# A change to a kernel

A Trainium2 kernel in raw Bass. Each change is traced through the code before it is run; then its result is given, and at the end why.

## The inputs

From the reference program:

~~~python
D_MODEL = 1024
BATCH = 1
SEQ = 256
DEPTH = 2
N_META = 16
N_MIXERS = 2
N_A_LAYERS = (DEPTH + 1) // 2
N_B_LAYERS = DEPTH // 2
DA_HEADS = 8
DA_HEAD_DIM = D_MODEL // (2 * DA_HEADS)
DA_V_DIM = 2 * DA_HEAD_DIM
Q_BLOCK = 128
SUBLN_EPS = 1e-5
RW_HEAD_DIM = 64
RW_HEADS = D_MODEL // RW_HEAD_DIM
RW_DECAY_LORA = 64
RW_AAA_LORA = 64
RW_GATE_LORA = 160
RW_N_MIX = 6
RW_LNX_EPS = 64e-5
D_FF = 2816
N_EXPERTS = 8
TOP_K = 2
D_FF_EXPERT = 3584
LN_EPS = 1e-5
DEEPNORM_ALPHA = (2.0 * DEPTH) ** 0.25
DEEPNORM_BETA = (8.0 * DEPTH) ** -0.25
N_EVEN = (DEPTH + 1) // 2
N_ODD = DEPTH // 2
MLA_HEADS = 8
MLA_Q_RANK = 384
MLA_KV_RANK = 256
MLA_NOPE = 64
MLA_ROPE = 32
MLA_V = 64
MLA_QK = MLA_NOPE + MLA_ROPE
RET_HEADS = 8
RET_DK = 64
RET_DV = 64
RET_CHUNK = 128
RET_DECAY_BASE = 5.0
GLA_HEADS = 4
GLA_DK = 128
GLA_DV = 256
GLA_GATE_RANK = 16
GLA_TAU = 16.0
GLA_CHUNK = 64
CONV_W = 3
ROPE_THETA = 10000.0
EPS = 1e-6
EVEN_OUT = MLA_HEADS * MLA_V + RET_HEADS * RET_DV
def setup_inputs(seed=0):
    out = dict(first_inputs(seed))
    for name, value in second_inputs(seed + 1).items():
        if name != "x":
            out[name + "_2"] = value
    return out
def setup_inputs(seed=0):
    import zlib
    import numpy as np
    out = dict(_drawn_inputs(seed))
    spreads = {}
    factors = {'attn_lam_k2': 5.596,
     'attn_subln_g': 2.674,
     'rw_k_k': 3.286,
     'rw_lnx_g': 3.473,
     'rw_lnx_b': 3.015,
     'mla_q_norm_2': 8.0,
     'mla_kv_norm_2': 8.0,
     'mla_q_head_norm_2': 8.0,
     'mla_k_head_norm_2': 8.0,
     'ret_out_norm_2': 18.808,
     'mix_norm_odd_2': 2.926,
     'gla_b_gate_fwd_2': 3.871,
     'gla_b_gate_bwd_2': 3.927,
     'gla_out_norm_2': 19.209,
     'ffn_conv_b_2': 13.97,
     'ffn_norm_2': 8.0}
    for name, (base, spread) in spreads.items():
        noise = np.random.default_rng([zlib.crc32(name.encode()), seed]).standard_normal(out[name].shape)
        drawn = base * np.exp(spread * noise) if base else spread * noise
        out[name] = __import__('jax').numpy.asarray(drawn.astype(out[name].dtype))
    for name, factor in factors.items():
        out[name] = (out[name] * factor).astype(out[name].dtype)
    return out
~~~

## The kernel

This version passes the check below. Parts that the changes do not touch are left out, as marked.

~~~python
import numpy as np
import concourse.bass as bass
from concourse import mybir
from contextlib import ExitStack, nullcontext
D, T0, T1, C, C0 = 1024, 272, 256, 64, 16
FF, FE, NE = 2816, 3584, 8
ALPHA = float(4.0 ** 0.25)
LAM_INIT = 0.8 - 0.6 * float(np.exp(0.0))
BW = 3072
RING = 3
SLOTS = 2
PIECE = 1024
def tiles_of(name, get, nk, cols, wide=0):
    return [(name, get, nk, c0, cw, max(cw, wide)) for c0, cw in cols]
def cuts(n, w, c0=0):
    return [(c0 + i, min(w, n - i)) for i in range(0, n, w)]
# ... lines 17 to 82 left out
def pack_stream(inp):
# ... lines 84 to 87 left out
    for b, w in blocks:
        dst = out[off:off + 128 * w].reshape(128, w)
        for (name, get, nk, c0, cw, pw), x in b:
            src = get(inp)[:, c0:c0 + cw]
# ... lines 92 to 149 left out
def consts():
# ... lines 151 to 157 left out
    c = [("ident", 128, lambda _: np.eye(128, dtype=f)),
# ... lines 159 to 175 left out
        last = np.zeros((128, T0))
# ... lines 177 to 185 left out
def scan_consts():
    f = np.float32
    s, t = (np.arange(128) % 64)[:, None], np.arange(64)[None, :]
    c = [("gm0", 2 * C, lambda _: np.concatenate([s < t[:, 0:C], s <= t[:, 0:C]], axis=1).astype(f)),
         ("gm1", 2 * C, lambda _: np.concatenate([s > t[:, 0:C], s >= t[:, 0:C]], axis=1).astype(f)),
         ("id2", 64, lambda _: (s == t).astype(f)),
# ... lines 192 to 220 left out
    def on(self, *key):
        self.n += 1
        if key:
            assert self.at.setdefault(key, self.n) == self.n, key
        return self.sem, 1
    def mark(self, *key):
        assert self.at.setdefault(key, self.n) == self.n, key
    def now(self):
        return self.sem, self.n
# ... lines 230 to 235 left out
    def wait_ge(self, *events):
        for sem, v in events:
            if v > self.past.get(id(sem), 0):
                self.eng.wait_ge(sem, v)
                self.past[id(sem)] = v
# ... lines 241 to 256 left out
        self.at, self.gone = {}, {}
# ... lines 258 to 260 left out
    def take(self, key, n=1):
        b = self.turn
        if b % n or b + n > 8:
            b = -(-b // n) * n % 8
        self.turn = (b + n) % 8
        free = [ev for k in self.held[b:b + n] if k is not None for ev in self.gone.get(k, ())]
        self.held[b:b + n] = [key] * n
        self.at[key] = b
        return b, free
# ... lines 270 to 274 left out
    high, low, slot, before = {}, {}, {}, {}
# ... lines 276 to 325 left out
def build(nc, x_d, ws_d, par_d, con_d, dis_d, scn_d, rel_d, ow_d, moe_d, pos_d, out_d):
# ... lines 327 to 330 left out
    with ctx:
# ... lines 332 to 338 left out
        par_t, con_t, pos_t = sb("par", [128, np_]), sb("con", [128, nc_]), sb("pos", [128, 8], i32)
# ... lines 340 to 342 left out
        AB = 8 * T0
# ... lines 344 to 364 left out
        ps_t = ctx.enter_context(nc.psum_tensor("ps", [128, 8, 512], fp32))
        PS = ps_t[:, :, :]
        def par(n):
            return par_t[:, pc[n][0]:pc[n][0] + pc[n][1]]
        def con(n):
            return con_t[:, cc[n][0]:cc[n][0] + cc[n][1]]
# ... lines 371 to 385 left out
        pe, dv, ac, po = (Signal(sem(f"s_{n}_done")) for n in ("pe", "dve", "act", "pool"))
        s_in = {n: sem(f"s_in_{n}") for n in ("x", "par", "con", "pos", "dis", "scn", "rel", "ow", "moe")}
        IN_X, IN_PAR, IN_CON, IN_POS, IN_DIS, IN_SCN, IN_REL, IN_OW, IN_MOE = (
            (s_in[n], 16) for n in ("x", "par", "con", "pos", "dis", "scn", "rel", "ow", "moe"))
# ... lines 390 to 394 left out
        psum = Banks()
# ... lines 396 to 454 left out
        def tr(e, out, in_):
            k = in_.shape[0]
            return e.transpose(out, in_, con("ident")[0:k, 0:k])
        def warm_pe(w, e, key, n):
            b, free = psum.take(("warm", key))
            w.wait_ge(*free, IN_CON)
            def fill(n):
                for _ in range(n):
                    e.matmul(PS[:, b, 0:256], con("o1024"), con_t[:, WARM:WARM + 256], start=True, stop=True)
# ... lines 464 to 501 left out
        def colsum_pe(w, e, key, mat, src, n, T, *begin):
            b, free = psum.take(key)
            w.wait_ge(*free, IN_CON, *begin)
            for k in range(n):
                last = e.matmul(PS[:, b, 0:T], con(mat), src[:, k, :], start=k == 0, stop=k == n - 1)
            last.then_inc(*pe.on(*key))
        def residual_pe(w, e, name, x, T, key, src, fill=None, each=0):
            def mean(k):
                w.wait_ge(dv[key, "residual", k])
                return e.matmul(PS[:, b, 0:T], con("o1024"), src[:, k, :], start=k == 0, stop=k == 7)
# ... lines 512 to 522 left out
        def layer_norm_pe(w, e, key, tmp, T):
            b, free = psum.take((key, "var"))
            w.wait_ge(*free)
            for k in range(8):
                w.wait_ge(ac[key, "square", k])
                last = e.matmul(PS[:, b, 0:T], con("o1024"), tmp[:, k, :], start=k == 0, stop=k == 7)
# ... lines 529 to 549 left out
        def layer_norm_act(w, e, key, src, dst, tmp, small, g, bb, x, *free, then=None):
# ... lines 551 to 554 left out
            e.activation(small, PS[:, psum[key, "var"], 0:small.shape[1]], ACT.Sqrt, bias=con("eps")[:, 0:1]).then_inc(*ac.on(key, "root"))
            psum.gone[key, "var"] = [ac.now()]
            for k in range(8):
                w.wait_ge(dv[key, "scaled", k - k % 2])
                e.activation(dst[:, k, :], src[:, k, :], ACT.Identity, scale=par(g)[:, k:k + 1], bias=par(bb)[:, k:k + 1]).then_inc(*ac.on(key, "out", k))
# ... lines 560 to 564 left out
        def rms_norm_pe(w, e, key, tmp, n, T, mat):
            b, free = psum.take((key, "var"))
            w.wait_ge(*free, IN_CON)
            for k in range(n):
                w.wait_ge(ac[key, "square", k])
                last = e.matmul(PS[:, b, 0:T], con(mat), tmp[:, k, :], start=k == 0, stop=k == n - 1)
# ... lines 571 to 632 left out
        def attention_pe(w, e):
# ... lines 634 to 686 left out
            for h in range(8):
                b, free = psum.take(("sub scale", h))
                w.wait_ge(*free, dv["sub scales"], IN_CON)
                e.matmul(PS[:, b, 0:T0], bc(con("ident")[0:8, h:h + 1], 128), a_small[0:8, :], start=True, stop=True).then_inc(*pe.on("sub scale", h))
# ... lines 691 to 773 left out
        def attention_act(w, e):
# ... lines 775 to 785 left out
            for h in range(8):
                e.activation(slope[:, h, :], con("ident"), ACT.Copy, scale=-2.0 ** (-1 - h)).then_inc(*ac.on())
# ... lines 788 to 875 left out
        def ffn_dve(w, e):
# ... lines 877 to 879 left out
            e.tensor_tensor(own_share, own_share, par("mu10"), SUB).then_inc(*dv.on("own share"))
# ... lines 881 to 903 left out
        Rr, Kr, KK, Vr, Yb = (at(i * AB, 8, T0) for i in range(5))
# ... lines 905 to 908 left out
        WHOLE = [(c0, C) for c0 in range(C0, T0, C)]
# ... lines 910 to 933 left out
        def project_pe(w, e):
# ... lines 935 to 937 left out
            for n, i in enumerate(tiles["rkv2"]):
# ... lines 939 to 943 left out
                last = e.matmul(PS[0:16, bs, 0:T0], con("heads64")[:, 14 - 2 * n:30 - 2 * n], XS[:, n % 2, :], start=n == 0, stop=n == 7)
# ... lines 945 to 948 left out
            for k in range(8):
                b, free = psum.take(("kk", k))
                w.wait_ge(*free, dv["kk scales"])
                for p in range(2):
                    last = e.matmul(PS[64 * p:64 * p + 64, b, 0:T0], bc(con("ident")[0:16, 2 * k + p:2 * k + p + 1], 64), ns16[0:16, :], start=True, stop=True)
# ... lines 954 to 971 left out
        def first_mix_dve(w, e, n):
            pair = (n - 2, n - 1)
            if 0 < n < 9:
                for k in pair:
                    v, m0 = XF8[:, k, :], par("mu00")[:, k:k + 1]
                    w.wait_ge(ac["own share", k])
# ... lines 978 to 987 left out
        def first_mix_act(w, e, n):
            if n < 8:
                w.wait_ge(ac["ln01", "out", n], dv["own share"])
                e.activation(XF8[:, n, :], X[:, n, :], ACT.Identity, scale=own_share[:, n:n + 1]).then_inc(*ac.on("own share", n))
# ... lines 992 to 1030 left out
        def project_act(w, e):
            first_mix_act(w, e, 8)
            w.wait_ge(*bar("ffn"))
            for m, dst in enumerate((Rr, Kr, Vr)):
# ... lines 1035 to 1051 left out
            e.activation(HA, PS[:, psum["la", 0], 0:T0], ACT.Copy).then_inc(*ac.on())
            psum.gone["la", 0] = [ac.now()]
            ac.mark("project")
        def late_act(w, e):
            for _ in range(3):
                yield
            for n, r in enumerate((128, 32)):
                w.wait_ge(pe["lg", n])
                e.activation((HG, HG2[0:32])[n], PS[0:r, psum["lg", n], 0:T0], ACT.Sigmoid).then_inc(*ac.on("lg", n))
                psum.gone["lg", n] = [ac.now()]
                yield
            yield
        def project_pool(w, e):
            w.wait_ge(*bar("ffn"))
            w.wait_ge(pe["after", "rkv2"])
            e.dma_start(scn, scn_d).then_inc(s_in["scn"], 16)
            po.mark("project")
        sc, ns = columns(scan_consts())
        scn = cut(scan_t, 8 * 8 * T0, ns)
        def sn(name):
            return scn[:, sc[name][0]:sc[name][0] + sc[name][1]]
        ka_rest, ka_rest2 = (cut(scan_t, 8 * 8 * T0 + ns + 8 * i, 8) for i in range(2))
        ring_flat = ring[:, :, :].rearrange("p a b -> p (a b)")
        class Direction:
            def __init__(self, n, t, o):
                self.BK, self.AR = cut(scan_t, n * 4 * AB, 2, 8, T0), cut(scan_t, n * 4 * AB + 2 * AB, 2, 8, T0)
                self.flat = cut(scan_t, n * 4 * AB, 4 * AB)
                self.t1, self.t2 = ([cut(t, o + (2 * hf + i) * 4 * T0, 4, T0) for hf in range(2)] for i in range(2))
                def tile(*shape):
                    nonlocal o
                    v = cut(t, o, *shape)
                    o += int(np.prod(shape))
                    return v
                self.G = tile(16, 2 * C)
                self.X, self.Y, self.T = (tile(8, 64) for _ in range(3))
                self.Z = self.T
                self.BKt = tile(8, 2, 64)
                self.NV = tile(16, 64)
                self.S = cut(scan_t, 8 * 8 * T0 + sc["w2"][0] + 512 * n, 8, 64)
                self.PC = cut(scan_t, 8 * 8 * T0 + ns + 16, 8, 5) if n == 0 else tile(8, 5)
                self.chunks = CHUNKS[n]
                self.last = len(self.chunks) - 1
                self.mask = sn(f"gm{n}")
                self.x_level, self.y_level = ("lu", "ld") if n == 0 else ("ld", "lu")
                self.x_side, self.y_side = (1, 0) if n == 0 else (0, 1)
# ... lines 1097 to 1103 stand in the diff
            return slice(64 * p + 32 * q, 64 * p + 32 * q + 32)
        def part(j, i, n=64):
            return own(j ^ (i // 4), n)
        def g_slot(i, p):
            return 8 * (i // 2 % 2) + 4 * p + 2 * (i // 4) + i % 2
        def y_slot(i, p):
            return 4 * p + i % 4
        def bank(b, i):
            return b + i // 4
        def col(i, n=64):
            return slice(64 * (i % 4), 64 * (i % 4) + n)
        def side(v, lv, s):
            m = 2 ** lv
            if len(v.shape) == 2:
                return v.rearrange("q (b s m) -> q b s m", s=2, m=m)[:, :, s, :]
            return v.rearrange("q i (b s m) -> q i b s m", s=2, m=m)[:, :, :, s, :]
        def halves(v, lv):
            return v.rearrange("q (i b m) -> q i b m", i=8, m=2 ** lv)
        def spread(v, lv):
            return v.rearrange("q x (i t) -> q (x i) t", i=4)[:, :, 0:32].rearrange("q i (b m) -> q i b m", m=2 ** lv)
        def level_mask(name, lv, s, n=8):
            m = side(sn(f"{name}{lv}").bitcast(u32), lv, s)
            return m[:, None, :, :].broadcast_to([128, n, 32 // 2 ** lv, 2 ** lv])
        def eights(b, n=64):
            return PS[:, b:b + 2, 0:256].rearrange("q x (i t) -> q x i t", i=4)[:, :, :, 0:n]
        def pairs(v):
            return v.rearrange("q (x i) t -> q x i t", x=2)
        def fours(v, lv):
            return v.rearrange("q x (i b m) -> q x i b m", i=4, m=2 ** lv)
        PREPARE, LEAD = 6, 6
        VV, va1, gate = KK, HW, Rr
        oc, nw = columns(out_weights())
        ow = cut(Kr.rearrange("p a t -> p (a t)"), 0, nw)
        BEFORE_GATES = 28
        def wo(name, k):
            return ow[:, oc[name][0] + 128 * k:oc[name][0] + 128 * k + 128]
        def streams(steps, bonus, late):
            runs = [steps(n) for n in range(2)]
            for _ in range(LEAD):
                next(late, None)
                next(runs[0])
            next(runs[1])
            for _ in range(PREPARE - 2):
                next(runs[1])
                next(runs[0])
            next(runs[1])
            runs.append(bonus())
            while runs:
                runs = [g for g in runs if next(g, "end") != "end"]
        def y_first(n, c0):
            return (c0 < 144) == (n == 0)
        def levels(cn):
            return 6 if cn == C else 4
        def window(d, j, i, c0):
            a = j * AB + i * T0 + c0
            return d.flat[:, a:a + 64]
        def scan_pe(w, e):
            w.wait_ge(ac["project"], IN_SCN)
            def steps(n):
                d = dirs[n]
                for hf in range(2):
                    for name, src in (("w2", HW), ("a2", HA)):
                        for i in range(4):
                            b, free = psum.take((name, n, hf, i))
                            w.wait_ge(*free)
                            c = 128 * (4 * hf + i)
                            e.matmul(PS[:, b, 0:T0], sn(name)[64 * n:64 * n + 64, c:c + 128], src[64 * n:64 * n + 64, :], start=True, stop=True).then_inc(
                                *pe.on(name, n, hf, i))
                        yield
                yield
                if n == 0:
                    warm_pe(w, e, "decays", 12)
                yield
                warm_pe(w, e, ("prepared", n), 10)
                w.wait_ge(dv["prepared", n, 1], IN_CON)
                for ci, (c0, cn) in enumerate(d.chunks):
                    u = (n, ci)
                    cs = slice(c0, c0 + cn)
                    for q in range(2):
                        b, free = psum.take(("G", *u, q), 2)
                        w.wait_ge(*free)
                        for i, p in HEADS:
                            if i // 2 % 2 == q:
                                x = 128 * (g_slot(i, p) % 4)
                                for j in range(2):
                                    out = PS[part(j, i), b + p, x:x + 2 * C].rearrange("s (r t) -> s r t", r=2)
                                    if cn == C:
                                        last = e.matmul(out, window(d, j, i, c0)[own(p)], d.AR[own(p), :, i, cs], start=True, stop=True)
# ... lines 1192 to 1216 stand in the diff
                        b, free = psum.take(("T", *u, lv), 2)
                        w.wait_ge(*free, dv["Y", *u, lv - 1])
                        for i, p in HEADS:
                            last = e.matmul(fours(PS[own(p, cn), b:b + 2, 0:128], lv)[:, i // 4, i % 4], d.G[part(0, i, cn), g_slot(i, p), 0:cn],
                                            side(d.Y[part(0, i, cn), y_slot(i, p), :], lv, d.y_side), start=True, stop=True)
                        last.then_inc(*pe.on("T", *u, lv))
                        yield
                        w.wait_ge(ac["T", *u, lv], dv["X", *u, lv - 1])
                        if lv < levels(cn) - 1:
                            b, free = psum.take(("Y", *u, lv), 2)
                            w.wait_ge(*free)
                            for i, p in HEADS:
                                last = e.matmul(spread(PS[part(0, i), b:b + 2, :], lv)[:, y_slot(i, p)], d.X[own(p, cn), i, :],
                                                side(d.T[own(p, cn), i, :], lv, d.y_side), start=True, stop=True)
                            last.then_inc(*pe.on("Y", *u, lv))
                        b, free = psum.take(("X", *u, lv), 2)
                        w.wait_ge(*free)
                        for i, p in HEADS:
                            for q in range(2):
                                last = e.matmul(spread(PS[quarter(p, q), b:b + 2, :], lv)[:, i], d.T[own(p, cn), i, 32 * q:32 * q + 32],
                                                side(d.X[own(p, cn), i, :], lv, d.x_side), start=True, stop=True)
                        last.then_inc(*pe.on("X", *u, lv))
                        yield
                    b, free = psum.take(("Z", *u), 2)
                    w.wait_ge(*free, ac["Vt", *u])
                    for i, p in HEADS:
                        last = e.matmul(PS[own(p, cn), bank(b, i), col(i)], d.G[part(1, i, cn), g_slot(i, p), 0:cn], d.NV[part(1, i, cn), 2 * i + p, :], start=i % 4 == 0, stop=not ci and i % 4 == 3)
                    if ci:
                        last.then_inc(*pe.on())
                        across = pe.now()
                        w.wait_ge(dv["S", n, ci - 1])
                        w.wait_ge(across)
                        for i, p in HEADS:
                            for q in range(2):
                                last = e.matmul(PS[quarter(p, q), bank(b, i), col(i)], d.AR[own(p), 0, i, c0 + 32 * q:c0 + 32 * q + 32], d.S[own(p), i, :], start=False, stop=i % 4 == 3)
                    last.then_inc(*pe.on("Z", *u))
                    yield
                    b, free = psum.take(("N", *u), 2)
                    w.wait_ge(*free, ac["Z", *u], dv["X", *u, levels(cn) - 1])
                    for i, p in HEADS:
                        last = e.matmul(PS[part(0, i), b + p, col(i)], d.X[own(p, cn), i, :], d.Z[own(p, cn), i, :], start=True, stop=True)
                    last.then_inc(*pe.on("N", *u))
                    yield
                    if ci < d.last:
                        b, free = psum.take(("S", *u), 2)
# ... lines 1262 to 1265 left out
                    if ci:
                        for i, p in STRAIGHT:
                            for q in range(2):
                                last = e.matmul(PS[quarter(p, q), bank(by, i), col(i, cn)], d.S[own(p), i, 32 * q:32 * q + 32], d.AR[own(p), 1, i, cs], start=i % 4 == 0, stop=False)
# ... lines 1270 to 1272 left out
                    if ci < d.last:
                        w.wait_ge(ac["BKt", *u])
                        for i, p in STRAIGHT:
                            last = e.matmul(PS[own(p), bank(b, i), col(i)], d.BKt[:, i, p, :], d.NV[:, 2 * i + p, :], start=i % 4 == 0, stop=i % 4 == 3)
# ... lines 1277 to 1282 left out
                    for i, p in STRAIGHT:
                        last = e.matmul(PS[own(p), bank(by, i), col(i, cn)], d.NV[:, 2 * i + p, :], d.G[:, g_slot(i, p), C:C + cn], start=not ci and i % 4 == 0, stop=i % 4 == 3)
                    last.then_inc(*pe.on("y", *u))
                    yield
            def bonus():
                for k in range(8):
                    for n in range(2):
                        b, free = psum.take(("out a", n, k))
                        w.wait_ge(*free)
                        e.matmul(PS[:, b, 0:T0], sn("a2")[64 * n:64 * n + 64, 128 * k:128 * k + 128], HA[64 * n:64 * n + 64, :], start=True, stop=True).then_inc(
# ... lines 1293 to 1299 left out
                colsum_pe(w, e, ("quad", 7), "blk", VV[:, 7:8, :], 1, T0, dv["quad", 7])
                for _ in range(BEFORE_GATES):
                    yield
                for k in range(8):
                    b, free = psum.take(("gate", k))
                    w.wait_ge(*free, IN_OW)
                    e.matmul(PS[:, b, 0:T0], wo("g2", k), HG, start=True, stop=False)
                    e.matmul(PS[:, b, 0:T0], wo("g2b", k)[0:32, :], HG2[0:32, :], start=False, stop=True).then_inc(*pe.on("rwkv gate", k))
                    yield
            streams(steps, bonus, late_pe(w, e))
            pe.mark("scan")
        lam_w = -float(np.exp(-0.5))
        def scan_act(w, e):
            w.wait_ge(IN_SCN, IN_PAR)
            def steps(n):
                d = dirs[n]
                for hf in range(2):
                    d0 = slice(4 * hf, 4 * hf + 4)
                    t1, t2 = d.t1[hf], d.t2[hf]
                    for name, dst, bias in (("w2", t1, f"w0{n}"), ("a2", t2, f"a0{n}")):
                        for i in range(4):
                            w.wait_ge(pe[name, n, hf, i])
                            e.activation(dst[:, i, :], PS[:, psum[name, n, hf, i], 0:T0], ACT.Sigmoid, bias=par(bias)[:, 4 * hf + i:4 * hf + i + 1]).then_inc(
                                *ac.on("sigmoid", name, n, hf, i))
                            psum.gone[name, n, hf, i] = [ac.now()]
                        if name == "a2":
                            w.wait_ge(ac.now(), dv["k_a rest"])
                            for i in range(4):
                                k = 4 * hf + i
                                e.activation(d.BK[:, 1, k, :], t2[:, i, :], ACT.Identity, scale=par("k_a")[:, k:k + 1], bias=ka_rest[:, k:k + 1]).then_inc(*ac.on())
                            ac.mark("key factors", n, hf)
                        yield
                for hf in range(2):
                    t1, cum = d.t1[hf], d.AR[:, 0, 4 * hf:4 * hf + 4, :]
                    w.wait_ge(dv["cumulated", n, hf])
                    e.activation(d.AR[:, 1, 4 * hf:4 * hf + 4, :], cum, ACT.Exp, scale=lam_w).then_inc(*ac.on("decay", n, hf))
                    e.activation(t1, cum, ACT.Exp, scale=-lam_w).then_inc(*ac.on("inverse decay", n, hf))
                    yield
                def identity(ci):
                    if ci <= d.last:
                        w.wait_ge(*([pe["N", n, ci - 1]] if ci else [dv["prepared", n, 1]]))
                        for v in (d.X, d.Y):
                            e.activation(v, sn("id2")[:, None, :].broadcast_to([128, 8, 64]), ACT.Copy).then_inc(*ac.on())
                        ac.mark("identity", n, ci)
# ... lines 1344 to 1360 stand in the diff
                        w.wait_ge(pe["T", *u, lv])
                        b = psum["T", *u, lv]
                        e.activation(side(d.T.rearrange("q (x i) t -> q x (i t)", x=2), lv, d.y_side), PS[:, b:b + 2, 0:128].rearrange("q x (i m) -> q x i m", m=2 ** lv), ACT.Copy).then_inc(*ac.on("T", *u, lv))
                        psum.gone["T", *u, lv] = [ac.now()]
                        yield
                        yield
                    w.wait_ge(pe["Z", *u])
                    e.activation(pairs(d.Z), eights(psum["Z", *u]), ACT.Copy).then_inc(*ac.on("Z", *u))
                    psum.gone["Z", *u] = [ac.now()]
                    yield
                    w.wait_ge(pe["N", *u])
                    b = psum["N", *u]
                    for x in range(2):
                        e.activation(d.NV[own(x), 8 * x:8 * x + 8, :].rearrange("q (i p) t -> q p i t", p=2), PS[own(x), b:b + 2, 0:256].rearrange("q p (i t) -> q p i t", i=4), ACT.Identity, scale=real[own(x)]).then_inc(*ac.on())
                    ac.mark("N", *u)
                    psum.gone["N", *u] = [ac.now()]
                    yield
                    if ci < d.last:
                        identity(ci + 1)
                        yield
                    if cn < C:
                        continue
                    if y_first(n, c0):
                        w.wait_ge(pe["y", *u])
                        e.activation(pairs(Yb[:, :, c0:c0 + cn]), eights(psum["y", *u], cn), ACT.Copy).then_inc(*ac.on("y", c0))
                        psum.gone["y", *u] = [ac.now()]
                    yield
            def bonus():
                for k in range(8):
                    for n, v in ((0, VV[:, k, :]), (1, va1)):
                        w.wait_ge(pe["out a", n, k], dv["prepared", 1, 1], *([dv["out b", k - 1]] if n and k else []))
                        e.activation(v, PS[:, psum["out a", n, k], 0:T0], ACT.Sigmoid, bias=par(f"a0{n}")[:, k:k + 1]).then_inc(*ac.on("out a", n, k))
                        psum.gone["out a", n, k] = [ac.now()]
                    yield
                    yield
                    w.wait_ge(dv["out b", k])
                    e.activation(VV[:, k, :], VV[:, k, :], ACT.Identity, scale=par("k_a")[:, k:k + 1], bias=ka_rest2[:, k:k + 1]).then_inc(*ac.on("key of out", k))
                    yield
                    yield
                for _ in range(BEFORE_GATES):
                    yield
                w.wait_ge(dv["quad", 7])
                for k in range(8):
                    yield
# ... lines 1405 to 1409 left out
        def scan_dve(w, e):
# ... lines 1411 to 1414 left out
            def steps(n):
                d = dirs[n]
                for hf in range(2):
# ... lines 1418 to 1420 left out
                    for i in range(4):
                        cum, ld = A[:, i, :], t1[:, i, :]
                        if n == 1:
                            cum, ld = cum[:, ::-1], ld[:, ::-1]
                        w.wait_ge(ac["sigmoid", "w2", n, hf, i])
                        e.tensor_tensor_scan(cum, sn(f"begin{n}"), ld, 0.0, MUL, ADD).then_inc(*dv.on())
                    dv.mark("cumulated", n, hf)
                    yield
                    w.wait_ge(ac["sigmoid", "a2", n, hf, 3])
                    e.tensor_tensor(B, KK[:, d0, :], t2, MUL).then_inc(*dv.on())
                    w.wait_ge(ac["key factors", n, hf])
                    e.tensor_tensor(K, K, Kr[:, d0, :], MUL).then_inc(*dv.on("keys", n, hf))
                    yield
                for hf in range(2):
                    d0 = slice(4 * hf, 4 * hf + 4)
                    kk, t1 = KK[:, d0, :], d.t1[hf]
                    A, R = d.AR[:, 0, d0, :], d.AR[:, 1, d0, :]
                    def split(v):
                        return v[:, :, C0:T0].rearrange("q i (c t) -> q i c t", t=C)
                    w.wait_ge(ac["decay", n, hf])
                    here, past, first = (slice(1, T0), slice(0, T0 - 1), 0) if n == 0 else (slice(0, T0 - 1), slice(1, T0), C - 1)
                    if n == 0:
                        e.tensor_copy(d.PC[:, d0, 0:1], R[:, :, C0 - 1:C0]).then_inc(*dv.on())
                    e.tensor_copy(d.PC[:, d0, 1:5], split(R)[:, :, :, C - 1 - first]).then_inc(*dv.on())
                    w.wait_ge(ac["inverse decay", n, hf])
                    e.scalar_tensor_tensor(out=A[:, :, here], in0=kk[:, :, here], scalar=-1.0, in1=R[:, :, past], op0=MUL, op1=MUL).then_inc(*dv.on())
                    w.wait_ge(dv.now())
                    e.tensor_scalar(split(A)[:, :, :, first], split(kk)[:, :, :, first], -1.0, None, MUL).then_inc(*dv.on())
                    if n == 0:
                        e.tensor_scalar(A[:, :, 0:1], kk[:, :, 0:1], -1.0, None, MUL).then_inc(*dv.on())
                    e.tensor_tensor(R, Rr[:, d0, :], R, MUL).then_inc(*dv.on())
                    B, K = d.BK[:, 0, d0, :], d.BK[:, 1, d0, :]
                    e.tensor_tensor(B, B, t1, MUL).then_inc(*dv.on())
                    e.tensor_tensor(K, K, t1, MUL).then_inc(*dv.on("prepared", n, hf))
                    yield
                for ci, (c0, cn) in enumerate(d.chunks):
                    u = (n, ci)
                    for q in range(2):
                        b = psum["G", *u, q]
                        w.wait_ge(pe["G", *u, q])
                        z = 2 * C if cn == C else cn
                        e.tensor_tensor(d.G[:, 8 * q:8 * q + 8, 0:z].rearrange("s (p k) t -> s p k t", p=2), PS[:, b:b + 2, :].rearrange("s x (i t) -> s x i t", i=4)[:, :, :, 0:z],
                                        d.mask[:, None, None, 0:z].broadcast_to([128, 2, 4, z]), MUL).then_inc(*dv.on())
                        psum.gone["G", *u, q] = [dv.now()]
                        yield
                    w.wait_ge(ac["identity", *u], dv.now(), pe["Ut", *u])
# ... lines 1467 to 1473 stand in the diff
                        for p in range(2):
                            k = g_slot(4 * x, p)
                            e.copy_predicated(d.X[own(p), 4 * x:4 * x + 4, d.x_side:cn:2].rearrange("s (q i) t -> s q i t", q=2), m[own(x)], g[own(x), :, k:k + 2, d.x_side:cn:2]).then_inc(*dv.on())
                    dv.mark("X", *u, 0)
                    yield
                    for lv in range(1, levels(cn)):
                        yield
                        if lv < levels(cn) - 1:
                            b = psum["Y", *u, lv]
                            w.wait_ge(pe["Y", *u, lv])
                            e.copy_predicated(side(d.Y, lv, d.y_side), level_mask(d.y_level, lv, d.y_side), spread(PS[:, b:b + 2, :], lv)).then_inc(*dv.on("Y", *u, lv))
                            psum.gone["Y", *u, lv] = [dv.now()]
                        w.wait_ge(pe["X", *u, lv])
                        b = psum["X", *u, lv]
                        e.copy_predicated(side(d.X, lv, d.x_side), level_mask(d.x_level, lv, d.x_side), spread(PS[:, b:b + 2, :], lv)).then_inc(*dv.on("X", *u, lv))
                        psum.gone["X", *u, lv] = [dv.now()]
                        yield
                    yield
                    yield
                    if ci < d.last:
                        b = psum["S", *u]
                        c = 1 + c0 // C if cn == C else 0
                        decay = d.PC[:, :, c:c + 1].broadcast_to([128, 8, 64])
                        w.wait_ge(pe["S", *u])
                        if ci:
                            e.tensor_tensor(pairs(d.S), pairs(d.S), eights(b), ADD).then_inc(*dv.on())
                            psum.gone["S", *u] = [dv.now()]
                            w.wait_ge(dv.now())
                            e.tensor_tensor(d.S, d.S, decay, MUL).then_inc(*dv.on("S", *u))
                        else:
                            e.tensor_tensor(pairs(d.S), eights(b), pairs(decay), MUL).then_inc(*dv.on("S", *u))
                            psum.gone["S", *u] = [dv.now()]
                        yield
                    if cn < C:
                        continue
                    if not y_first(n, c0):
                        b = psum["y", *u]
                        w.wait_ge(pe["y", *u], ac["y", c0])
                        y = Yb[:, :, c0:c0 + cn]
                        e.tensor_tensor(pairs(y), pairs(y), eights(b, cn), ADD).then_inc(*dv.on())
                        psum.gone["y", *u] = [dv.now()]
                    yield
            def quad(k):
                if k >= 0:
                    w.wait_ge(pe["quad", k])
                    e.tensor_tensor(VV[:, k, :], PS[:, psum["quad", k], 0:T0], Vr[:, k, :], MUL).then_inc(*dv.on("bonus", k))
# ... lines 1520 to 1553 left out
        def out_pe(w, e):
            w.wait_ge(*bar("scan"))
            for k in range(8):
                b, free = psum.take(("centred", k))
                w.wait_ge(*free, IN_CON)
                e.matmul(PS[:, b, 0:T1], con("centre"), Yb[:, k, C0:T0], start=True, stop=True).then_inc(*pe.on("centred", k))
            b, free = psum.take(("y var",))
            w.wait_ge(*free)
            for k in range(8):
                w.wait_ge(ac["y square", k])
                last = e.matmul(PS[0:16, b, 0:T1], con("heads64")[:, 14 - 2 * k:30 - 2 * k], SQ[:, k, 0:T1], start=k == 0, stop=k == 7)
# ... lines 1565 to 1575 left out
        def out_act(w, e):
# ... lines 1577 to 1582 left out
            e.activation(rs[0:16, 0:T1], PS[0:16, psum["y var",], 0:T1], ACT.Sqrt, bias=con("eps")[0:16, 2:3]).then_inc(*ac.on("y root"))
# ... lines 1584 to 1621 left out
        def out_pool(w, e):
            w.wait_ge(*bar("scan"))
            w.wait_ge(IN_CON)
            e.tensor_copy(heads_out[0:16], bc(con("ident")[0:16, 0:16, None], 16, 64)).then_inc(*po.on("heads out"))
# ... lines 1626 to 1635 left out
        def take(*shape):
            nonlocal moe_o
            v = cut(moe_ar, moe_o, *shape)
            moe_o += int(np.prod(shape))
            return v
        m_con = take(nm)
        iota, before, ones = (m_con[:, mc[n][0]:mc[n][0] + 128] for n in ("iota", "lt", "ones"))
# ... lines 1643 to 1736 left out
        def router_dve(w, e):
# ... lines 1738 to 1757 left out
            for j in range(2):
# ... lines 1759 to 1763 left out
                e.tensor_tensor(g2[:, j], g2[:, j], con("before").rearrange("p (e j) -> p e j", e=8), MUL).then_inc(*dv.on())
# ... lines 1765 to 1882 left out
        def few_act(w, e):
# ... lines 1884 to 1899 left out
            def kept(x):
                w.wait_ge(pf["down", NF * (x + 1) - 1], af["choice turned", x], *([pf["scattered", x - 1, 1]] if x else []))
                e.activation(OE[0].rearrange("p (n c) -> p n c", n=2), PS[:, 4:6, :], ACT.Identity, scale=gate_of[x % 2]).then_inc(*af.on("kept", x))
# ... lines 1903 to 2112 left out
        def moe_end_act(w, e):
# ... lines 2114 to 2116 left out
            e.activation(row[:, 10:11], con("o1024")[:, 0:1], ACT.Sqrt).then_inc(*ac.on())
# ... lines 2118 to 2121 left out
            e.activation(row[:, 6:8], row[:, 4:6], ACT.Sqrt, scale=1.0 / 1024, bias=con("eps")[:, 0:1]).then_inc(*ac.on("row root"))
            split_high(w, e, "after moe", pieces=(2,))
            for p in range(4):
                if p % 2 == 0:
                    w.wait_ge(pe["summed", p])
                    for d in (2 * p, 2 * p + 1):
                        src, g, b = summed(d)
                        e.activation(X2[:, d, :], src, ACT.Identity, bias=b, scale=g).then_inc(*ac.on("n_even", "input", d))
# ... lines 2130 to 2138 left out
        class Scaled:
# ... lines 2140 to 2145 left out
            def high_act(self, w, e, k, *free):
                w.wait_ge(self.input(k), IN_PAR, *free)
                e.activation(self.x.h[:, k, :], self.src[:, k, :], ACT.Identity, scale=self.gain(k)).then_inc(*ac.on("high", self.x.name, k))
# ... lines 2149 to 2160 left out
            def root_table_act(self, w, e):
                w.wait_ge(ac.now(), IN_CON)
                e.activation(spare, con("o1024")[:, 0:1], ACT.Sqrt).then_inc(*ac.on())
            def sum_pe(self, w, e):
                b, free = psum.take((self.key, "var"))
                w.wait_ge(*free, IN_CON, dv[self.key, "sum", 7])
                e.matmul(PS[:, b, 0:T], con("o1024"), self.tmp[:, 0, :], start=True, stop=True).then_inc(*pe.on(self.key, "var"))
            def scale_act(self, w, e):
                w.wait_ge(pe[self.key, "var"], IN_CON)
                e.activation(self.scale, PS[:, psum[self.key, "var"], 0:T], ACT.Sqrt, bias=con("eps")[:, 1:2]).then_inc(*ac.on(self.key, "root"))
# ... lines 2171 to 2174 left out
            def by_token_pe(self, w, e):
                b, free = psum.take((self.key, "by token"))
                w.wait_ge(*free, dv[self.key, "scale"])
                for j in range(2):
                    last = e.matmul(PS[:, b, j:j + 1], self.scale[0:1, 128 * j:128 * j + 128], con("ident")[0:1, 0:1], start=True, stop=True)
# ... lines 2180 to 2246 left out
        def even_pe(w, e):
# ... lines 2248 to 2258 left out
            for a, (norm, n, mat) in enumerate(((n_q, 3, "o384"), (n_kv, 2, "o256"))):
                for j in range(2):
                    w.wait_ge(dv["low rank squares"])
                    last = e.matmul(PS[:, b, 2 * a + j:2 * a + j + 1], norm.tmp[:, 0, 128 * j:128 * j + 128], con(mat)[:, 0:1], start=True, stop=True)
# ... lines 2263 to 2339 left out
            for k in range(4):
                w.wait_ge(ac["ret square", k])
                last = e.matmul(PS[0:8, b, 0:T], con("heads64")[:, 14 - 2 * k:22 - 2 * k], TMP[:, 4 + k, :], start=k == 0, stop=k == 3)
# ... lines 2343 to 2350 left out
        def even_act(w, e):
# ... lines 2352 to 2366 left out
            for n, i in enumerate(tiles["e_t"]):
# ... lines 2368 to 2378 left out
                e.activation(KQV[:, 1, a:a + cw], PS[:, psum["e_t", n, 1], 0:cw], ACT.Identity, scale=e_token[:, 1:2]).then_inc(*ac.on("e_t", n))
# ... lines 2380 to 2391 left out
            e.activation(lr_scale, PS[:, psum["low rank",], 0:4], ACT.Sqrt, bias=con("eps")[:, 1:2]).then_inc(*ac.on("low rank root"))
            psum.gone["low rank",] = [ac.now()]
            def head_root(a):
                m = heads[a][2]
                w.wait_ge(dv["head sums", a])
                e.activation(ss[:, 1, m:m + 2], ss[:, 0, m:m + 2], ACT.Sqrt, scale=1.0 / 96, bias=con("eps")[:, 1:2]).then_inc(*ac.on("head roots", a))
            w.wait_ge(dv["low rank scale"])
            for n, i in enumerate(tiles["uq"]):
                if n:
                    split_high(w, e, i)
                for j in range(2):
                    w.wait_ge(pe["uq", n, j])
                    e.activation(QM[:, j, 4 * n:4 * n + 4, :], PS[:, psum["uq", n, j], 0:384].rearrange("p (h c) -> p h c", h=4), ACT.Identity,
# ... lines 2405 to 2409 left out
            for n, i in enumerate(tiles["ukv"]):
                split_high(w, e, i)
                for j in range(2):
                    v, r = PS[:, psum["ukv", n, j], 0:512].rearrange("p (h c) -> p h c", h=4), lr_scale[:, 2 + j:3 + j]
                    w.wait_ge(pe["ukv", n, j])
                    e.activation(KM[:, j, 4 * n:4 * n + 4, 0:64], v[:, :, 0:64], ACT.Identity, scale=r).then_inc(*ac.on())
                    e.activation(VM[:, j, 4 * n:4 * n + 4, :], v[:, :, 64:128], ACT.Identity, scale=r).then_inc(*ac.on())
# ... lines 2417 to 2476 left out
            e.activation(e_small[0:8, :], PS[0:8, psum["ret squares",], 0:T], ACT.Sqrt, bias=con("eps")[0:8, 1:2]).then_inc(*ac.on("ret root"))
# ... lines 2478 to 2486 left out
        def even_dve(w, e):
            w.wait_ge(dv.now(), IN_POS, IN_CON)
            e.tensor_copy(posf[:, 0:2], pos_t[:, 0:2]).then_inc(*dv.on())
            def angle(i):
# ... lines 2491 to 2493 left out
                for j in range(2):
                    e.tensor_scalar(a[:, j, :], con(f"inv{hlf}"), posf[:, j:j + 1], None, MUL).then_inc(*dv.on())
# ... lines 2496 to 2663 left out
        def even_pool(w, e):
# ... lines 2665 to 2669 left out
            e.tensor_copy(head_rows[0:8], bc(con("ident")[0:8, 0:8, None], 8, 64)).then_inc(*po.on("head rows"))
# ... lines 2671 to 2676 left out
        def conv(n_):
# ... lines 2678 to 2695 left out
            def conv_act(w, e):
# ... lines 2697 to 2700 left out
                for n, i in enumerate(tiles[up]):
                    f, s = n // 2, n // 2 % 2
                    split_high(w, e, i)
                    if n % 2 == 0:
# ... lines 2705 to 2707 left out
                        e.activation(cv[s], gp[s][:, 0:256], ACT.Identity, scale=par(f"cw{n_}0")[:, f:f + 1]).then_inc(*ac.on(stage, "tap", f))
# ... lines 2709 to 2807 left out
        def odd_pe(w, e):
# ... lines 2809 to 2887 left out
            for h in range(4):
                w.wait_ge(ac["gla square", h])
                for v in range(2):
                    last = e.matmul(PS[0:4, b, 0:T], con("s256")[:, 3 - h:7 - h], g_TMP[:, 2 * h + v, :], start=h + v == 0, stop=h + v == 4)
# ... lines 2892 to 2895 left out
            for h in range(4):
                last = e.matmul(PS[:, b + h // 2, T * (h % 2):T * (h % 2) + T], bc(con("ident")[0:4, h:h + 1], 128), g_rs[0:4, :], start=True, stop=True)
# ... lines 2898 to 2901 left out
        def odd_act(w, e):
# ... lines 2903 to 2911 left out
            for n in range(2):
                for h in range(4):
                    w.wait_ge(pe["decay", n, h])
                    e.activation(LA[n][:, h, :], PS[:, psum["decay", n, h], 0:T], ACT.Identity, bias=par(("b_gf", "b_gb")[n])[:, h:h + 1]).then_inc(*ac.on())
# ... lines 2916 to 2929 left out
            def values(n):
# ... lines 2931 to 2933 left out
                e.activation(GV[:, 1, THIRDS[n]:THIRDS[n] + width(i)], PS[:, psum["o_v", n, 1], 0:width(i)], ACT.Identity, scale=g_token[:, 1:2]).then_inc(*ac.on())
# ... lines 2935 to 2978 left out
            e.activation(g_rs[0:4, :], PS[0:4, psum["gla squares",], 0:T], ACT.Sqrt, bias=con("eps")[0:4, 1:2]).then_inc(*ac.on("gla root"))
# ... lines 2980 to 2987 left out
        def odd_dve(w, e):
# ... lines 2989 to 3067 left out
            e.copy_predicated(at_, bc(con("gm1")[:, None, :], 8, 64).bitcast(u32), score[1]).then_inc(*dv.on("gla scores"))
# ... lines 3069 to 3164 left out
        def sp_program(w, e):
            e.dma_start(xt[:, :].rearrange("p (n t) -> p n t", n=8), x_d).then_inc(s_in["x"], 16)
            off = 0
            for bi, (b, n) in enumerate(blocks):
# ... lines 3169 to 3194 left out
                if bi == 1:
                    e.dma_start(con_t[:, :], con_d).then_inc(s_in["con"], 16)
# ... lines 3197 to 3248 left out
~~~

## The check

Each version is built for the chip and then run in the instruction-level simulator with its race detector on. The run must end, and the outputs must be finite and agree with the reference within bounds. A version can fail by a data race, a semaphore race, a deadlock, NaN or inf, wrong values, a read of memory that it has not written, or a refusal by the build. The simulator fills memory that was never written with NaN and refuses most reads of bytes that still belong to an earlier tile.

## Change 1, to the kernel above

~~~diff
--- before.py
+++ after.py
@@ -1097,7 +1097,6 @@
         dirs = [Direction(0, ring_flat, BW + 256), Direction(1, arena, tail_o)]
         HEADS = [(i + 4 * x, p) for i in range(4) for x in range(2) for p in range(2)]
         STRAIGHT = [(i, p) for i in range(8) for p in range(2)]
-        TILES = [i + 4 * x for i in range(4) for x in range(2)]
         def own(p, n=64):
             return slice(64 * p, 64 * p + n)
         def quarter(p, q):
@@ -1192,25 +1191,20 @@
                                     else:
                                         last = e.matmul(out[:, 0, 0:cn], window(d, j, i, c0)[own(p)], d.AR[own(p), 0, i, cs], start=True, stop=True)
                         last.then_inc(*pe.on("G", *u, q))
-                        if q == 0:
-                            b, free = psum.take(("Vt", *u))
-                            w.wait_ge(*free)
-                            for i in TILES:
-                                x = 128 * (i % 4)
-                                last = e.matmul(PS[part(1, i), b, x:x + 128], Vr[:, i, c0:c0 + 64], con("ident"), start=True, stop=True)
-                            last.then_inc(*pe.on("Vt", *u))
                         yield
                     b, free = psum.take(("Ut", *u), 2)
                     w.wait_ge(*free)
                     for i, p in HEADS:
                         last = e.matmul(PS[part(0, i, cn), b + p, col(i, cn)], d.AR[own(p), 0, i, cs], d.BK[own(p), 0, i, cs], start=True, stop=True)
                     last.then_inc(*pe.on("Ut", *u))
+                    for i, p in HEADS:
+                        last = e.matmul(PS[part(1, i), b + p, 256 + 64 * (i % 4):320 + 64 * (i % 4)], Vr[own(p), i, c0:c0 + 64], sn("id2")[own(p)], start=True, stop=True)
+                    last.then_inc(*pe.on("Vt", *u))
                     b, free = psum.take(("BKt", *u), 2)
                     w.wait_ge(*free)
                     for j in range(2):
-                        for i in TILES:
-                            x = 128 * (i % 4)
-                            last = e.matmul(PS[part(j, i), bank(b, i), x:x + 128], window(d, j, i, c0), con("ident"), start=True, stop=True)
+                        for i, p in HEADS:
+                            last = e.matmul(PS[part(j, i), b + p, 64 * i:64 * i + 64], window(d, j, i, c0)[own(p)], sn("id2")[own(p)], start=True, stop=True)
                     last.then_inc(*pe.on("BKt", *u))
                     yield
                     for lv in range(1, levels(cn)):
@@ -1344,17 +1338,17 @@
                 identity(0)
                 for ci, (c0, cn) in enumerate(d.chunks):
                     u = (n, ci)
-                    w.wait_ge(pe["Vt", *u])
                     real = sn("rows")[:, int(cn < C):int(cn < C) + 1]
-                    for x in range(2):
-                        e.activation(d.NV[own(1 - x), 8 * x:8 * x + 8, :].rearrange("q i t -> q (i t)"), PS[own(1 - x), psum["Vt", *u], :], ACT.Identity, scale=real[own(1 - x)]).then_inc(*ac.on())
-                    ac.mark("Vt", *u)
-                    psum.gone["Vt", *u] = [ac.now()]
                     yield
                     yield
+                    w.wait_ge(pe["Vt", *u])
+                    b = psum["Ut", *u]
+                    for x in range(2):
+                        e.activation(d.NV[own(1 - x), 8 * x:8 * x + 8, :].rearrange("q (i p) t -> q p i t", p=2), PS[own(1 - x), b:b + 2, 256:512].rearrange("q p (i t) -> q p i t", i=4), ACT.Identity, scale=real[own(1 - x)]).then_inc(*ac.on())
+                    ac.mark("Vt", *u)
                     w.wait_ge(pe["BKt", *u])
                     b = psum["BKt", *u]
-                    e.activation(d.BKt.rearrange("q (x i) p t -> q x (i p t)", x=2), PS[:, b:b + 2, :], ACT.Copy).then_inc(*ac.on("BKt", *u))
+                    e.activation(d.BKt.rearrange("q i p t -> q p i t"), PS[:, b:b + 2, :].rearrange("q p (i t) -> q p i t", i=8), ACT.Copy).then_inc(*ac.on("BKt", *u))
                     psum.gone["BKt", *u] = [ac.now()]
                     yield
                     for lv in range(1, levels(cn)):
@@ -1467,7 +1461,7 @@
                     b = psum["Ut", *u]
                     m = sn(f"{d.y_level}0")[:, 0:cn].bitcast(u32)
                     e.copy_predicated(pairs(d.Y[:, :, 0:cn]), m[:, None, None, :].broadcast_to([128, 2, 4, cn]), eights(b, cn)).then_inc(*dv.on("Y", *u, 0))
-                    psum.gone["Ut", *u] = [dv.now()]
+                    psum.gone["Ut", *u] = [dv.now(), ac["Vt", *u]]
                     m = sn(f"{d.x_level}0")[:, d.x_side:cn:2].bitcast(u32)[:, None, None, :].broadcast_to([128, 2, 2, cn // 2])
                     g = d.G.rearrange("s (q k) t -> s q k t", q=2)
                     for x in range(2):
~~~

### Trace

1. Hunks in order.
 - Hunk 1 drops `TILES`.
 - Hunk 2 (PE) drops the one-bank take `("Vt", *u)` and its transposes. After `pe.on("Ut", *u)`, 16 Vt matmuls now go into columns 256..511 of Ut's banks, then `pe.on("Vt", *u)`. BKt becomes 32 matmuls per head, bank `b + p`, column `64 * i`, against `sn("id2")`.
 - Hunk 3 (ACT) moves the Vt evacuation two yields later, reads `psum["Ut", *u]` columns 256:512 and drops Vt's own release. The BKt read gets a new view.
 - Hunk 4 (DVE) makes Ut's release `[dv.now(), ac["Vt", *u]]`.

2. `TILES`: the printed uses are the Vt and BKt loops, and both are rewritten with `HEADS`. Some lines are left out, but no printed use remains.

3. Is `id2` ready and right? `scan_pe` begins with `w.wait_ge(ac["project"], IN_SCN)`, and the constant is `s == t` with `s = arange(128) % 64`. So rows 0..63 and rows 64..127 each hold a 64x64 identity, and `sn("id2")[own(p)]` transposes 64 rows. The line with `IN_SCN` closes it.

4. Vt values.
 - Trip i=0, p=0: stationary `Vr[0:64, 0, c0:c0+64]`, output partitions `part(1, 0)` = 64..127, bank b, columns 256..319.
 - Trip i=4, p=1: rows 64..127 of `Vr`, partitions 0..63, bank b+1, columns 256..319.
 - Trip i=7, p=1: partitions 0..63, bank b+1, columns 448..511.
 - ACT with x=0 reads partitions 64..127, both banks, as `q p i t`, into `NV[own(1), 0:8]` seen as `(i p)`. Slot 2i+p gets bank p, column block i. With x=1, slot 8+2(i%4)+p gets the same layout from partitions 0..63.
 The later reader uses `d.NV[part(1, i, cn), 2 * i + p, :]`, so the indices agree.

5. BKt values. For j=0, i=0, p=0: partitions 0..63, bank b, columns 0..63. For j=0, i=5, p=1: partitions 64..127, bank b+1, columns 320..383. For j=1, i=7, p=1: partitions 0..63, bank b+1, columns 448..511. Both partition halves of both banks are filled over j=0,1. ACT reads `[128, 2, 8, 64]` as `q p i t` and writes `d.BKt` viewed as `q p i t`, so `BKt[:, i, p, :]` is bank p, block i. Values hold, and each operand has one partition dim and at most three free dims.

6. Do row tiles meet in one bank? Vt's stationary starts at row 64p and its output is bank b+p, and BKt has the same pairing. Ut before it also has rows `own(p)` and bank `b + p`. So row tile 0 only writes bank b and row tile 1 only bank b+1. The expression `b + p` closes the hazard of two TensorE row tiles in one bank.

7. Written bits: each Vt matmul has `start=True` and clears the bits of its bank and quadrants, Ut's columns included. The Trainium skill's PSUM page says that only bits are cleared and data stays, and no Ut group is still accumulating, since each Ut matmul is `start=True, stop=True`. Ut's values survive.

8. Bank rotation and deadlock. Before, a chunk took G 2, Vt 1, G 2, Ut 2, BKt 2; from an even turn the single take forces one skipped bank. Now the takes are 2, 2, 2, 2. Ut's banks are released by DVE's level-0 copy and by `ac["Vt", *u]`. ACT marks Vt just before its wait on `pe["BKt", *u]`; PE issues Vt before BKt in the same step. `ac["Vt", *u]` is still marked, for Z's wait `*free, ac["Vt", *u]`. N of the previous chunk, which reads and writes `NV`, precedes in ACT order. Fewer banks are taken and no release moves past the PE work it depends on. No cycle is seen in the printed lines.

9. NV overwritten early? ACT's Vt for chunk ci+1 writes `NV` halves that the previous chunk's y and S matmuls read. PE issues those before Ut and Vt of ci+1, and ACT waits on `pe["Vt", *u]`, a matmul increment. The PSUM page says matmuls complete in program order, so the old reads are over. Previously the wait was on the earlier Vt; the new one is later still.

10. Stale Ut rows for cn=16: Ut writes partitions 0..15 or 64..79 only, while DVE reads all 128 in columns up to 207. The w2 and a2 matmuls (`PS[:, b, 0:T0]`, 272 columns) pass over all eight banks before, so the bytes are written; the predicate decides use.

11. Who touches Ut's two banks at once? PE order is 16 Ut matmuls, `last.then_inc(*pe.on("Ut", *u))`, then 16 Vt matmuls into banks b and b+1, then `pe.on("Vt", *u)`. DVE's wait is `w.wait_ge(ac["identity", *u], dv.now(), pe["Ut", *u])`, then `copy_predicated(..., eights(b, cn))`, which reads partitions 0..127 of banks b and b+1, columns 0..255. Is anything in that wait later than Vt?
 - `pe["Ut", *u]` is the count just before Vt's first matmul completes.
 - `ac["identity", *u]` follows `pe["N", n, ci - 1]` or `prepared`, both before this chunk's Ut.
 - - `dv.now()` is DVE's own newest increment, and ACT's Vt read is not awaited here.
 So with n=0, ci=0 the DVE read may start while Vt for i=0, p=0 writes partitions 64..127 of bank b. Bytes are disjoint, but bank and quadrants are the same.

12. Is that pair covered by something else? The PSUM page states that a TensorE write and a VectorE access to one bank x 32-partition quadrant collide even at disjoint columns, without arbitration; it asks for semaphores by bank, not by address. Step 6's pairing does not help, because DVE reads both banks over all partitions. The new release `[dv.now(), ac["Vt", *u]]` orders only the next owner of the bank.

13. A second pair: ACT waits `pe["Vt", *u]` and reads columns 256:512 of the same banks, and DVE's Ut read has no order against it either way. The page counts reads against reads of two engines as a collision too. In the old code Vt had its own bank by `psum.take(("Vt", *u))`, so neither pair existed.

14. Weighing. Values, shapes, operands, releases and deadlock close. What stays open is the unordered sharing of Ut's banks: PE's Vt writes against DVE's Ut read first, then ACT's Vt read against DVE's. Nothing in the printed lines orders them, on every one of the nine chunks. Whether it is met depends on the detector treating same-bank, different-column accesses as conflicts, which the check's wording on bank conflicts suggests. The forecast is a data race by PSUM bank, with a real chance of passing if only overlapping bytes count.

Verdict before the run: it fails with a data race (chance of passing: 42 in 100).

### Result

The version failed with a data race.

~~~text
PsumBankConflict: PSUM bank conflict (core 0): DVE READ(ps) and the earlier Activation READ(ps) both use PSUM bank 4, partitions 0-31, and nothing orders them: the earlier instruction is Activation instruction #452 and engine DVE is only synchronized with Activation instructions through #450.
Prior Instruction I-46185 : ACT Activation out=[dt.float32@ring_set+8448:[[9216, 64], [64, 2], [128, 4], [1, 64]]] in=[dt.float32@ps_set+2304:[[4096, 64], [512, 2], [1, 256]], 0, dt.float32@scan_t_set+17729:[[21440, 64], [1, 1]], 0] func=ActivationFunctionType.Identity  update:S[s_act_done]++1
Current Instruction I-38110 : DVE CopyPredicated wait:S[s_pe_done]>=250 out=[dt.float32@ring_set+5888:[[9216, 128], [64, 8], [1, 16]]] in=[dt.uint32@scan_t_set+17800:[[21440, 128], [0, 2], [0, 4], [1, 16]], dt.float32@ps_set+2048:[[4096, 128], [512, 2], [64, 4], [1, 16]]]  update:S[s_dve_done]++1
~~~

## Trying a fix

Step 13 found it: Activation #452 is the x=1 read of bank 4 from column 256, and the DVE CopyPredicated, synchronized only through #450, reads Ut there. Waiting for ac["Vt", *u] before that copy also closes step 11's PE-write pair, because ACT waits for pe["Vt", *u].

~~~diff
--- before.py
+++ after.py
@@ -1458,5 +1458,5 @@
                         psum.gone["G", *u, q] = [dv.now()]
                         yield
-                    w.wait_ge(ac["identity", *u], dv.now(), pe["Ut", *u])
+                    w.wait_ge(ac["identity", *u], ac["Vt", *u], dv.now(), pe["Ut", *u])
                     b = psum["Ut", *u]
                     m = sn(f"{d.y_level}0")[:, 0:cn].bitcast(u32)
~~~

The copy now follows both ACT reads of the shared banks and, through them, every Vt matmul. The new risk is a deadlock, but ACT reaches Vt in the third step of a chunk, as PE and DVE reach Ut, and Vt needs only PE work issued before BKt, never this copy. No tile or bank is added. A fault hidden behind this one remains possible in the left-out lines, so a pass is likely but not certain. Chance of passing: 88 in 100.

The patched version passed the check.

The run confirms that the wait orders DVE's copy behind ACT's reads and Vt's writes; it was not run on a chip. The patch cures the fault, keeps the shared banks and gives up overlap between copy and reads. "Vt needs only PE work" is false: its ACT queue place also follows waits such as `dv["prepared", n, 1]`. Separate banks for Vt through `psum.take` would be another place to mend.

## Why change 1 failed

The deciding rule is the one on the Trainium skill's PSUM page: two engines on one bank and quadrant collide, with disjoint columns and with read against read included. Before the change the separate take of `("Vt", *u)` kept Vt away from Ut's banks, so no order was needed there. A chip would be harmed when the accesses overlap: the page reports the error and wrong data. No chip was run.

The trace in hindsight. The forecast was right. Steps 11 to 13 decided it; step 13 names the reported pair.

Step 1 is false where it says "32 matmuls per head"; the loops give 2 x 16 = 32 in all, two per head. Step 8 is wrong that N "reads and writes `NV`": the N matmuls read `d.X` and `d.Z`, and ACT's N only writes `NV`; its place in ACT's order stands.

Step 14 ranked "PE's Vt writes against DVE's Ut read first"; the message reports ACT's read instead. The write pair is likewise unordered in the printed waits of the failing version, and the patched version orders both pairs. Step 14's "nine chunks" rests on `CHUNKS`, which is not printed. Step 14 also leans on "the check's wording on bank conflicts", but the check names data races and says nothing of banks.

The doubt whether different columns of one bank count is settled: they do. The failing run left step 8's freedom from deadlock untested; the patched version, which keeps those takes and releases and adds one wait, ran to the end.

To carry over. When a change packs a second result into unused columns of a PSUM bank, check that every engine's access to that bank and quadrant is ordered against every other engine's, reads included; disjoint columns do not separate them.
